# A change to a kernel

A Trainium2 kernel in raw Bass. Each change is traced through the code before it is run; then its result is given, and at the end why.

## The inputs

From the reference program:

~~~python
D_MODEL = 1024
BATCH = 1
SEQ = 1024
DEPTH = 1
DEC_BATCH = 8
DEC_SEQ = 16
PAST_LEN = 512
CHUNK = 64
N_MEM = 256
FOX_HEAD_DIM = 64
FOX_HEADS = D_MODEL // 128
FOX_WIDTH = FOX_HEADS * FOX_HEAD_DIM
POOL_WINDOWS = (2, 4, 8, 16)
POOL_GROUPS = 4
POOL_WIDTH = D_MODEL // 2
POOL_GROUP_DIM = POOL_WIDTH // POOL_GROUPS
POOL_HIST = 15
MEM_HEADS = 4
MEM_WIDTH = D_MODEL // 2
MEM_HEAD_DIM = MEM_WIDTH // MEM_HEADS
N_BRANCH = 3
D_FF = 4 * D_MODEL
Q_BLOCK = 128
EPS = 1e-6
FORGET_BIAS = 2.0
SPLIT_SIZES = (FOX_WIDTH, FOX_WIDTH, FOX_WIDTH, FOX_HEADS, POOL_WIDTH, MEM_WIDTH, N_BRANCH * D_MODEL)
IN_DIM = 3 * FOX_WIDTH + FOX_HEADS + POOL_WIDTH + MEM_WIDTH + N_BRANCH * D_MODEL
kernel_name = 'fox_pool_memory_hybrid_stream_step'
_drawn_inputs = setup_inputs
def setup_inputs(seed: int = 0) -> dict:
    key = jax.random.key(seed)
    ks = jax.random.split(key, 24)
    def nrm(k, shape, scale=1.0):
        return scale * jax.random.normal(k, shape, jnp.float32)
    D = D_MODEL
    return {
        'x_prompt': nrm(ks[0], (BATCH, SEQ, D)),
        'x_sample': nrm(ks[1], (DEC_BATCH, DEC_SEQ, D)),
        'mem_prompt': nrm(ks[2], (BATCH, N_MEM, D)),
        'cache_fox_k': nrm(ks[3], (DEPTH, DEC_BATCH, PAST_LEN, FOX_HEADS, FOX_HEAD_DIM)),
        'cache_fox_v': nrm(ks[4], (DEPTH, DEC_BATCH, PAST_LEN, FOX_HEADS, FOX_HEAD_DIM)),
        'cache_fox_logf': jax.nn.log_sigmoid(FORGET_BIAS + nrm(ks[5], (DEPTH, DEC_BATCH, PAST_LEN, FOX_HEADS), 0.5)),
        'cache_pool': nrm(ks[6], (DEPTH, DEC_BATCH, POOL_HIST, POOL_WIDTH)),
        'cache_mem_k': nrm(ks[7], (DEPTH, DEC_BATCH, N_MEM, MEM_HEADS, MEM_HEAD_DIM)),
        'cache_mem_v': nrm(ks[8], (DEPTH, DEC_BATCH, N_MEM, MEM_HEADS, MEM_HEAD_DIM)),
        'g_attn': 1.0 + nrm(ks[9], (DEPTH, D), 0.1),
        'w_in': nrm(ks[10], (DEPTH, D, IN_DIM), D ** -0.5),
        'b_f': FORGET_BIAS + nrm(ks[11], (DEPTH, FOX_HEADS), 0.1),
        'w_pool': nrm(ks[12], (DEPTH, POOL_GROUPS, POOL_GROUP_DIM, POOL_GROUP_DIM), POOL_GROUP_DIM ** -0.5),
        's_pool': 1.0 + nrm(ks[13], (DEPTH, POOL_WIDTH), 0.1),
        'g_mem': 1.0 + nrm(ks[14], (DEPTH, D), 0.1),
        'w_mkv': nrm(ks[15], (DEPTH, D, 2 * MEM_WIDTH), D ** -0.5),
        'w_br_fox': nrm(ks[16], (DEPTH, FOX_WIDTH, D), FOX_WIDTH ** -0.5),
        'w_br_pool': nrm(ks[17], (DEPTH, POOL_WIDTH, D), POOL_WIDTH ** -0.5),
        'w_br_mem': nrm(ks[18], (DEPTH, MEM_WIDTH, D), MEM_WIDTH ** -0.5),
        'w_out': nrm(ks[19], (DEPTH, D, D), D ** -0.5),
        'g_mlp': 1.0 + nrm(ks[20], (DEPTH, D), 0.1),
        'w_up': nrm(ks[21], (DEPTH, D, D_FF), D ** -0.5),
        'w_down': nrm(ks[22], (DEPTH, D_FF, D), D_FF ** -0.5),
        'g_final': 1.0 + nrm(ks[23], (D,), 0.1),
    }
def setup_inputs(seed=0):
    import zlib
    import numpy as np
    out = dict(_drawn_inputs(seed))
    spreads = {}
    factors = {}
    for name, (base, spread) in spreads.items():
        noise = np.random.default_rng([zlib.crc32(name.encode()), seed]).standard_normal(out[name].shape)
        drawn = base * np.exp(spread * noise) if base else spread * noise
        out[name] = __import__('jax').numpy.asarray(drawn.astype(out[name].dtype))
    for name, factor in factors.items():
        out[name] = (out[name] * factor).astype(out[name].dtype)
    return out
~~~

## The kernel

This version passes the check below. Parts that the changes do not touch are left out, as marked.

~~~python
from contextlib import ExitStack
from dataclasses import dataclass
import concourse.bass as bass
from concourse import mybir
ALU = mybir.AluOpType
ACT = mybir.ActivationFunctionType
F32 = mybir.dt.float32
F32R = mybir.dt.float32r
AX_X = mybir.AxisListType.X
P = 128
BIG = 2.0 ** 127
EPS = 1e-6
# ... lines 13 to 23 left out
def encoder_program(nc, x_prompt, x_sample, mem_prompt, cache_fox_k, cache_fox_v, cache_fox_logf, cache_pool,
# ... lines 25 to 29 left out
    SEQ = x_prompt.shape[1]
    NB, NQ = x_sample.shape[0], x_sample.shape[1]
    PAST = cache_fox_k.shape[2]
    FH, FD = cache_fox_k.shape[3], cache_fox_k.shape[4]
    MH, MD = cache_mem_k.shape[3], cache_mem_k.shape[4]
    NMEM = mem_prompt.shape[1]
# ... lines 36 to 40 left out
    BT = FW // P
    QT = SEQ // P
# ... lines 43 to 45 left out
    MT = NMEM // P
    ST = PAST // P
# ... lines 48 to 50 left out
    assert NB * NQ == P and FH * NQ == P and FW == PW == MH * MD == 512 and T == 3 * TB and SEQ == 1024
# ... lines 52 to 55 left out
    LAST = SEQ - 2 * TB
# ... lines 57 to 68 left out
    negc_p = nc.dram_tensor("negc_prompt", (FH // 2, 2 * SEQ), F32, kind="Internal").ap()
    negc_s = nc.dram_tensor("negc_sample", (NB * FH * NQ, PAST + NQ), F32, kind="Internal").ap()
    mem_kt = nc.dram_tensor("mem_kt", (P, MH, NMEM), F32, kind="Internal").ap()
    mem_q = nc.dram_tensor("mem_q", (P, MH, T), F32, kind="Internal").ap()
    o_fox = nc.dram_tensor("o_fox", (P, BT, SEQ), F32, kind="Internal").ap()
    o_mem = nc.dram_tensor("o_mem", (P, BT, SEQ), F32, kind="Internal").ap()
# ... lines 75 to 78 left out
    def add(kind, i, j=0, src=None, kt=KT, blocks=3, halves=None, hi=0):
        last = plan[-1] if plan else None
# ... lines 81 to 103 left out
    for p in range(BT):
# ... lines 105 to 108 left out
        add("vturn", p, halves=3, hi=3)
# ... lines 110 to 114 left out
    for h in range(MH):
        add("qm", h, src=win[:, :, C_QM + h * P:C_QM + (h + 1) * P])
# ... lines 117 to 128 left out
    at = {(s.kind, s.i, s.j): s for s in plan}
    over = {s.c: s.b + s.blocks for s in plan if s.c >= 0}
    beside = {}
    def put(where, *what):
        beside.setdefault(where, []).append(what)
    for n, what in enumerate(("neg", "plus", "logf", "scan", "turn", "tok", "cs")):
        put(("memkv", n + 1, 0, 0), "forget", what)
    for g in range(BT):
        put(("u", g + 1, 0, 0) if g + 1 < BT else ("q", 0, 0, 0), "pool", g)
    for p in range(BT):
# ... lines 139 to 144 stand in the diff
    for s in range(3 * NB + 1):
        put(where[3 + s], "sample", 0, s)
    for g in range(BT):
        put(where[9 + 3 * g], "refill", 0, g)
    put(where[28], "mem_parts", 0)
    where = [(k, 1, n, x) for n in range(KT) for k, w in (("gate", 6), ("br", 3)) for x in range(w)]
    for s in range(BT * QT + 2):
        put(where[7 + s], "mem", s)
    put(where[7 + BT * QT + 1], "first", 1, 0)
    put(where[7 + BT * QT + 2], "first", 1, 1)
    for s in range(3 * NB + 1):
        put(where[7 + BT * QT + 3 + s], "sample", 1, s)
    for g in range(BT):
        put(("gate", 2, 0, 1 + g), "refill", 1, g)
    for n in range(KT):
        put(("gate", 2, KT - 1, 5) if n == 0 else ("out", n - 1, 0, 5), "x_turn", n)
    put(("up", 0, 0, 1), "rstd")
    with ExitStack() as ctx:
# ... lines 163 to 168 left out
        def tensor(name, shape, at, dt=F32):
            size = 4
            for n in shape[1:]:
                size *= n
            assert at % 32 == 0 and at + size <= SIZE, (name, at, size)
            return nc.alloc_sbuf_tensor_at(name, shape, dt, offset=BASE + at)
        def parts(name, shape, at):
            size = 4
            for n in shape[1:]:
                size *= n
            return [tensor(f"{name}_hi", shape, at, F32R), tensor(f"{name}_lo", shape, at + size, F32R)]
        A_AT, X_AT, W_AT = 0, 8 * KT * T, 8 * KT * T + 8 * BT * T
        C_AT = W_AT + 6 * 4 * KT * P
        A = parts("act", [P, KT, T], A_AT)
        X = parts("branch", [P, BT, T], X_AT)
        x_raw = tensor("branch_raw", [P, BT, T], X_AT + 4 * BT * T)
        w_raw = [tensor(f"w_raw{k}", [P, KT, P], W_AT + 4096 * k) for k in range(2)]
        W = [parts(f"w{k}", [P, KT, P], W_AT + 8192 + 8192 * k) for k in range(2)]
        ident = tensor("ident", [P, P], C_AT)
# ... lines 188 to 198 left out
        R_AT = C_AT + 1920
        R2_AT = R_AT + 44544
        R3_AT = R_AT + 76800
# ... lines 202 to 206 left out
        ME = parts("memn", [P, KT, NMEM], X_AT)
        f_x, f_e, f_nl = [tensor(f"f_{n}", [FH, T], R2_AT + 4608 * k) for k, n in enumerate(("x", "e", "nl"))]
        f_zero = tensor("f_zero", [NB * FH, SEQ], R2_AT + 13824)
        f_c = tensor("f_c", [FH, SEQ], R2_AT + 17920)
# ... lines 211 to 219 left out
        UW = 16 + SEQ + NB * UL
        u_t = [tensor(f"u{k}", [P, UW], R_AT + 5184 * k) for k in range(3)]
        pooled = tensor("pooled", [P, T], R_AT + 15552)
        p_hist = tensor("pool_hist", [NB * HIST, PW], R_AT + 20160)
        wp_raw = tensor("wpool_raw", [P, BT, P], R_AT + 22208)
# ... lines 225 to 231 stand in the diff
        gate0 = tensor("gate0", [P, T], R_AT + 36864)
        prod0 = [tensor(f"prod0{k}", [P, TB], R_AT + 41472 + 1536 * k) for k in range(2)]
        fq = parts("fox_q", [P, SEQ], R2_AT)
# ... lines 235 to 244 stand in the diff
                  p=tensor("foxs_p", [P, PAST + NQ], R_AT + 41984), block=tensor("foxs_block", [P, 512], R_AT + 44096),
                  bias=tensor("foxs_bias", [P, PAST + NQ], R_AT + 46144), v=parts("foxs_v", [P, ST, 512], R_AT + 48256),
                  qpad=parts("foxs_qpad", [P, 4 * (P + 2 * NQ)], R_AT + 64640),
                  vnraw=tensor("foxs_vnraw", [NQ, 512], R_AT + 69760), vn=parts("foxs_vn", [NQ, 512], R_AT + 71808))
        mk_raw = tensor("mem_k_raw", [P, MH, NMEM], R_AT)
        mv_raw = tensor("mem_v_raw", [P, MT, 512], R_AT + 4096)
        mk = parts("mem_k", [P, MH, NMEM], R_AT + 8192)
        mv = parts("mem_v", [P, MT, 512], R_AT + 16384)
        mq_raw = [tensor(f"mem_q_raw{k}", [P, SEQ], R_AT + 24576 + 4096 * k) for k in range(2)]
        mq = [parts(f"mem_q{k}", [P, SEQ], R_AT + 32768 + 8192 * k) for k in range(2)]
        mp = [tensor(f"mem_p{k}", [P, NMEM], R_AT + 49152 + 1024 * k) for k in range(2)]
        mpt = parts("mem_pt", [P, MT, 2 * P], R_AT + 51200)
        mo = [tensor(f"mem_o{k}", [P, SEQ], R_AT + 55296 + 4096 * k) for k in range(2)]
        mqs_raw = tensor("mqs_raw", [P, BT, P], R_AT + 63488)
        MQS = parts("mqs", [P, BT, P], R_AT + 65536)
        sm = dict(kraw=tensor("mems_kraw", [P, MT, 512], R_AT), vraw=tensor("mems_vraw", [P, MT, 512], R_AT + 4096),
                  kt=parts("mems_kt", [P, 4, MT * P], R_AT + 8192), v=parts("mems_v", [P, MT, 512], R_AT + 16384),
                  p=tensor("mems_p", [P, MT * P], R_AT + 24576), pt=parts("mems_pt", [P, MT, P], R_AT + 25600),
                  om=tensor("mems_om", [P, 512], R_AT + 27648), block=tensor("mems_block", [P, 512], R_AT + 29696),
                  os=tensor("mems_os", [P, 4, P], R_AT + 69632),
                  qpad=parts("mems_qpad", [P, 4 * (P + NQ)], R_AT + 31744))
        gate1 = tensor("gate1", [P, T], R3_AT + 1536)
        prod1 = [tensor(f"prod1{k}", [P, TB], R3_AT + 6144 + 1536 * k) for k in range(2)]
        prev = [tensor(f"prev{k}", [P, TB], R3_AT + 9216 + 1536 * k) for k in range(3)]
        M = parts("merge", [P, KT, T], R_AT)
        H = tensor("h", [P, KT, T], X_AT)
        E_AT = R_AT + 8 * KT * T
# ... lines 272 to 274 left out
        ones = tensor("ones", [P, P], E_AT + 16896)
        AC = [parts(f"ff{k}", [P, CH, T], R_AT + 8 * CH * T * k) for k in range(2)]
# ... lines 277 to 294 left out
        fs = group("forget", "neg", "exp", "plus", "ln", "logf", "neg_logf", "turned", "tok", "cache_in", "new_in",
# ... lines 296 to 301 left out
        at_s = group("at", "s_over", "s_read", "negmax", "exp", "recip", "p_ready", "t_over", "pt_hi", "pt_lo",
# ... lines 303 to 311 left out
        ou = group("out", "xtok_in0", "xtok_in1", "turned", "x", "hg_hi", "hg_lo", "sq", "acc", "ones", "summed",
# ... lines 313 to 318 left out
        def emptied(eng, b):
            eng.wait_ge(bank_free[b % 3], b // 3 + 1)
# ... lines 321 to 324 left out
        def tok_use(kind, i, j):
            return {"memturn": i, "kturn": 2 * MH + 6 * i + j, "vturn": 2 * MH + 6 * i + 3 + j,
                    "qm": 2 * MH + 6 * BT + 3 * i + j}[kind]
# ... lines 328 to 356 left out
        UNITS, PAIRS = 16 * BT, 8 * BT
# ... lines 358 to 360 left out
        def turned_tiles():
            return ps[:, 2:4, :].rearrange("p a (x q) -> p (a x) q", q=P)
        def pooled_view(u):
            return u[:, 16 + SEQ:UW].rearrange("p (b t) -> p b t", b=NB)
# ... lines 365 to 383 left out
        samples = [Samples(sf, True, ST, FH, QS, 0, heads_flat(cache_fox_k), heads_flat(cache_fox_v)),
# ... lines 385 to 388 left out
        def _(sp):
# ... lines 390 to 413 left out
            def forget(what):
# ... lines 415 to 418 left out
                if what == "scan":
                    sp.wait_ge(fs["neg_logf"], 1)
                    for i in range(NB):
                        sp.dma_start(f_ext[i * FH:(i + 1) * FH, PAST:PAST + NQ],
                                     f_nl[:, SEQ + i * NQ:SEQ + (i + 1) * NQ]).then_inc(fs["new_in"], 16)
                if what == "tok":
                    sp.wait_ge(fs["c"], 1)
                    sp.dma_start(negc_p.rearrange("a (b s) -> (a b) s", b=2), f_c[:]).then_inc(fs["c_stored"], 16)
                    sp.wait_ge(fs["tok"], 1)
# ... lines 428 to 435 left out
            def load_negc(p):
                if p:
                    sp.wait_ge(at_s["s_read"], 16 * p)
                else:
                    finished(sp, at["mix", BT - 1, 0].b + 2)
# ... lines 441 to 444 left out
            def load_keys(a, i):
                if a.base + i:
                    sp.wait_ge(sa["kt_over"], 4 * (a.base + i))
                sp.dma_start(a.b["kraw"][:], a.kd[i]).then_inc(sa["k_in"], 16)
# ... lines 449 to 451 left out
                sp.dma_start(a.b["vraw"][:], a.vd[i]).then_inc(sa["v_in"], 16)
                if a.new:
                    sp.dma_start(sf["vnraw"][:], vs_out[i * NQ:(i + 1) * NQ, :]).then_inc(sa["vn_in"], 16)
            def load_bias(i):
                if i:
# ... lines 457 to 468 stand in the diff
                        load_bias(0)
                        load_values(samples[0], 0)
            def sample(k, s):
                a = samples[k]
                i, part = divmod(s, 3)
                if part == 1 and a.new and i + 1 < NB:
                    load_bias(i + 1)
                if part == 2 and i + 1 < NB:
                    load_values(a, i + 1)
                    if i + 2 < NB:
                        load_keys(a, i + 2)
                if a.new and s == 3 * NB - 3:
# ... lines 481 to 487 left out
                    for h in range(2):
                        sp.dma_start(mq_raw[h][:], mem_q[:, h, 0:SEQ]).then_inc(me[f"q_in{h}"], 16)
            def mem_parts():
                sp.wait_ge(sa["pv_over"], NB)
                sp.dma_start(mqs_raw[:], mem_q[:, :, SEQ:T]).then_inc(me["in"], 16)
            def mem(s):
                if s % QT == 4 and s // QT + 2 < MH and s < M_UNITS:
                    h = s // QT + 2
                    sp.wait_ge(me["q_lo"], h - 1)
                    sp.dma_start(mq_raw[h % 2][:], mem_q[:, h, 0:SEQ]).then_inc(me[f"q_in{h % 2}"], 16)
# ... lines 498 to 501 left out
                if s == 18:
                    sp.wait_ge(me["lo"], 3)
                    load_keys(samples[1], 0)
                    load_values(samples[1], 0)
            def refill(k):
                last = at["br", BRANCH.index(1) if k == 0 else 1, KT - 1]
                finished(sp, last.b + 2)
                sp.wait_ge(at_s["o_stored"], 16 * (BT + k * MH))
                for g in range(BT):
                    sp.dma_start(x_raw[:, g, 0:SEQ], (o_mem if k else o_fox)[:, g, :]).then_inc(xr["in"], 16)
            def beside_sp(what, *args):
                if what == "forget":
                    forget(*args)
                elif what == "fox":
                    fox(*args)
                elif what == "first" and args[1] == 1:
                    load_keys(samples[args[0]], 1)
# ... lines 519 to 524 left out
            def load_xtok(n):
                if n >= 2:
                    sp.wait_ge(ou["turned"], n - 1)
                elif n == 1:
                    emptied(sp, at["br", 2, KT - 1].b + 2)
                cs = slice(n * P, (n + 1) * P)
                sp.dma_start(xtok[n % 2][:, 0:QT, :], xp_rows[:, :, cs]).then_inc(ou[f"xtok_in{n % 2}"], 16)
                sp.dma_start(xtok[n % 2][:, QT, :], xs_rows[:, cs]).then_inc(ou[f"xtok_in{n % 2}"], 16)
            for s in plan[1:]:
# ... lines 534 to 540 stand in the diff
                    if s.kind == "q" and s.i and x == 0:
                        load_negc(s.i)
                    if s.kind == "mix" and s.i == BT - 1 and x == 2:
                        load_negc(0)
                    if s.kind == "out" and x == 0 and s.i + 1 < KT:
                        load_xtok(s.i + 1)
# ... lines 547 to 559 left out
                    if s.kind == "memturn" and s.i % 2 == 0:
                        emptied(sp, at["memkv", s.i, 0].b)
                        sp.dma_start(mem_kt[:, s.i // 2, :], kst[0][:]).then_inc(kst_stored, 16)
                    if s.kind in ("memturn", "kturn", "vturn") or s.kind == "qm" and x % 2:
                        j = x // 2 if s.kind == "qm" else x
                        n = tok_use(s.kind, s.i, j)
                        buf, stored = tok[n % 2], tok_stored[n % 2]
# ... lines 567 to 571 left out
                        elif s.kind == "qm":
# ... lines 573 to 579 left out
                    if s.kind == "br" and s.i < 2:
                        i = 3 * s.j + x
                        if s.i == 0:
                            emptied(sp, s.b + x)
# ... lines 584 to 609 left out
        def _(pool):
            step = [0]
            def then_next(ins):
                step[0] += 1
                ins.then_inc(consts_step, 1)
                pool.wait_ge(consts_step, step[0])
            nc.gpsimd.memset(eps_t[:], EPS)
            then_next(nc.gpsimd.memset(ident[:], 0.0))
            nc.gpsimd.affine_select(out=ident[:], in_=ident[:], compare_op=ALU.not_equal, fill=1.0, base=0,
                                    pattern=[[-1, P]], channel_multiplier=1).then_inc(consts_made, 1)
            for t in range(16):
                nc.gpsimd.memset(cnt_col[:, t:t + 1], 1.0 / (t + 1))
            nc.gpsimd.memset(ones[:], 1.0)
            nc.gpsimd.memset(f_m3[:], 1.0)
            nc.gpsimd.memset(f_m4[:], 1.0)
            then_next(nc.gpsimd.memset(f_cm[:], 0.0))
            nc.gpsimd.affine_select(out=f_cm[:], in_=f_cm[:], compare_op=ALU.is_ge, fill=-BIG, base=0,
                                    pattern=[[-1, P]], channel_multiplier=1)
            nc.gpsimd.affine_select(out=f_m3[:], in_=f_m3[:], compare_op=ALU.is_equal, fill=0.0, base=0,
                                    pattern=[[-NQ, NB], [-1, NQ]], channel_multiplier=1)
            then_next(nc.gpsimd.affine_select(out=f_m4[:], in_=f_m4[:], compare_op=ALU.is_ge, fill=0.0,
                                              base=0, pattern=[[-NQ, NB], [-1, NQ]], channel_multiplier=1))
# ... lines 632 to 641 left out
                pool.wait_ge(sa["block_step"], n + 2)
                nc.gpsimd.affine_select(out=view, in_=view, compare_op=ALU.is_ge, fill=0.0, base=NQ - 1,
                                        pattern=[[NQ, a.heads], [0, 512 // a.heads]],
                                        channel_multiplier=-1).then_inc(sa["block"], 1)
            pool.wait_ge(at_s["s_over"], UNITS)
            for k in range(2):
                pool.wait_ge(prod_stored[k], 16 * 3 * KT // 2)
            head_blocks(samples[0])
            pool.wait_ge(me["q_lo"], MH)
            head_blocks(samples[1])
        @block.tensor
        def _(pe):
            def forget_block(s, j):
                if j == 0:
                    pe.wait_ge(w_lo[0], 1)
                pe.wait_ge(xn["done"], 3 * j + 3)
                for t in range(KT):
# ... lines 659 to 663 left out
            for t in range(NT + MT):
# ... lines 665 to 667 left out
                for k in range(KT):
                    last = nc.tensor.transpose(norm_banks(t)[:, k, :], xs[t % 3][:, k * P:(k + 1) * P], ident[:])
# ... lines 670 to 673 left out
            def forget(what):
                if what != "turn":
                    return
                pe.wait_ge(fs["logf"], 1)
                for t in range(NT):
                    last = nc.tensor.transpose(ps[:, 0, t * FH:(t + 1) * FH], f_x[:, t * P:(t + 1) * P],
                                               ident[0:FH, 0:FH])
                last.then_inc(fs["turned"], 1)
                pe.wait_ge(fs["cache_in"], 16 * ST)
                for t in range(ST):
                    last = nc.tensor.transpose(ps[0:NB * FH, 1, t * P:(t + 1) * P], f_cache[:, t, :], ident[:])
                last.then_inc(fs["cache_turned"], 1)
            def pool_turn(g):
                if g == 0:
                    pe.wait_ge(po["hist_in"], 16)
                    for k in range(BT):
                        last = nc.tensor.transpose(ps[:, 2, k * P:k * P + NB * HIST], p_hist[:, k * P:(k + 1) * P],
                                                   ident[0:NB * HIST, 0:NB * HIST])
# ... lines 692 to 695 left out
                for x in range(2):
                    last = nc.tensor.transpose(ps[:, 3, x * P:(x + 1) * P], u_f[:, x * P:(x + 1) * P], ident[:])
                last.then_inc(po["tail_t"], 1)
            def fox(p, s):
                n = 16 * p
                def scores(u):
                    h, i = divmod(u, QT)
# ... lines 703 to 715 left out
                def values(u):
                    j = (n + u) // 2
                    pe.wait_ge(at_s["pt_lo"], n + u + 1)
                    if j:
                        pe.wait_ge(at_s["o_done"], j)
                    blocks = u % QT + 1
                    for x in range(blocks):
                        lo = P if x == blocks - 1 else 0
                        for c, (a, z) in enumerate(COMBOS):
                            last = nc.tensor.matmul(ps[:, 4, lo:2 * P], fv[a][:, x, :],
                                                    fpt[z][:, x, lo:2 * P], start=(x == 0 and c == 0),
                                                    stop=(x == blocks - 1 and c == 2))
                    last.then_inc(at_s["pv_over"], 1)
                def turn(u):
                    pe.wait_ge(at_s["p_ready"], n + u + 1)
# ... lines 731 to 746 stand in the diff
                    pe.wait_ge(sa["k_in"], 16 * (c + 1))
                    if i == 0 and a.new:
                        pe.wait_ge(at_s["s_read"], UNITS)
                    elif i == 0:
                        pe.wait_ge(at_s["exp"], UNITS + M_UNITS)
                for j in (2 * part, 2 * part + 1):
                    if 4 * c + j >= 2:
                        pe.wait_ge(sa["kt_lo"], 4 * c + j - 1)
                    for t in range(a.tiles):
                        last = nc.tensor.transpose(ps[:, j % 2, t * P:(t + 1) * P],
                                                   a.b["kraw"][:, t, j * P:(j + 1) * P], ident[:])
                    last.then_inc(sa["kt_over"], 1)
            def sample(k, s):
                a, (i, part) = samples[k], divmod(s, 3)
                c, b = a.base + i, a.b
                def scores():
# ... lines 763 to 769 left out
                    elif a.new:
                        pe.wait_ge(at_s["pt_lo"], UNITS)
                    else:
                        pe.wait_ge(at_s["pt_lo"], UNITS + M_UNITS)
                    for j in range(4):
                        for n, (x, y) in enumerate(COMBOS):
# ... lines 776 to 779 left out
                            if a.new:
                                last = nc.tensor.matmul(ps[:, 3, 0:NQ], stat, KS[y][:, j, i * NQ:(i + 1) * NQ],
                                                        start=first, stop=end)
                    last.then_inc(sa["s_over"], 1)
                def values():
                    pe.wait_ge(sa["pt_lo"], c)
                    pe.wait_ge(sa["v_lo"], c)
                    for n, (x, y) in enumerate(COMBOS):
                        for t in range(a.tiles):
                            end = n == 2 and t == a.tiles - 1 and not a.new
                            last = nc.tensor.matmul(ps[:, 4, :], b["pt"][x][:, t, :], b["v"][y][:, t, :],
                                                    start=(n == 0 and t == 0), stop=end)
                        if a.new:
                            last = nc.tensor.matmul(ps[:, 4, :], b["pt"][x][0:NQ, a.tiles, :], b["vn"][y][:],
                                                    start=False, stop=(n == 2))
                    last.then_inc(sa["pv_over"], 1)
# ... lines 796 to 805 left out
                def turn():
                    pe.wait_ge(sa["p_ready"], c + 1)
                    if i:
                        pe.wait_ge(sa["om"], c)
                    if i and a.new:
                        pe.wait_ge(sa["o_done"], c)
                    elif a.new:
                        pe.wait_ge(at_s["o_done"], PAIRS)
                    elif i == 0:
                        pe.wait_ge(at_s["o_done"], PAIRS + M_PAIRS)
                    for t in range(a.tiles):
                        last = nc.tensor.transpose(ps[:, 4, t * P:(t + 1) * P], b["p"][:, t * P:(t + 1) * P], ident[:])
                    if a.new:
                        last = nc.tensor.transpose(ps[0:NQ, 3, P:2 * P], b["p"][:, a.tiles * P:a.width()], ident[:])
                    last.then_inc(sa["pt_over"], 1)
                if part == 0:
                    if i < NB:
                        scores()
                    if i:
                        values()
# ... lines 826 to 832 left out
                else:
                    turn()
                    if i + 1 < NB:
                        turn_keys(a, i + 1, 1)
            def mem(s):
                def scores(u):
                    h, i = divmod(u, QT)
# ... lines 840 to 843 left out
                    if u >= 2:
                        pe.wait_ge(at_s["exp"], UNITS + u - 1)
                    for c, (a, z) in enumerate(COMBOS):
                        last = nc.tensor.matmul(ps[:, u % 2, 0:NMEM], mq[h % 2][a][:, i * P:(i + 1) * P], mk[z][:, h, :],
                                                start=(c == 0), stop=(c == 2))
                    last.then_inc(at_s["s_over"], 1)
                def values(u):
                    h, j = u // QT, u // 2
                    pe.wait_ge(at_s["pt_lo"], UNITS + u + 1)
                    if j:
                        pe.wait_ge(at_s["o_done"], PAIRS + j)
                    else:
                        pe.wait_ge(sa["om"], NB)
                    for x in range(MT):
                        for c, (a, z) in enumerate(COMBOS):
                            last = nc.tensor.matmul(ps[:, 4, 0:2 * P], mv[a][:, x, h * P:(h + 1) * P],
                                                    mpt[z][:, x, :], start=(x == 0 and c == 0),
                                                    stop=(x == MT - 1 and c == 2))
                    last.then_inc(at_s["pv_over"], 1)
                def turn(u):
                    pe.wait_ge(at_s["p_ready"], UNITS + u + 1)
                    pe.wait_ge(at_s["pt_lo"], UNITS + u)
                    for x in range(MT):
                        last = nc.tensor.transpose(ps[:, 2, x * P:(x + 1) * P], mp[u % 2][:, x * P:(x + 1) * P], ident[:])
                    last.then_inc(at_s["t_over"], 1)
                if s < M_UNITS:
                    scores(s)
                if s >= 3 and s % 2:
                    values(s - 2)
                if 1 <= s <= M_UNITS:
                    turn(s - 1)
            def x_turn(n):
# ... lines 876 to 878 left out
                for t in range(NT):
                    last = nc.tensor.transpose(ps[:, t // 3, t % 3 * P:(t % 3 + 1) * P], xtok[n % 2][:, t, :], ident[:])
                last.then_inc(ou["turned"], 1)
            def rstd_sums():
                pe.wait_ge(ou["acc"], 3 * (KT - 1))
                pe.wait_ge(ou["x"], KT)
                for j in range(3):
                    last = nc.tensor.matmul(ps[:, j, 0:TB], ones[:], acc[:, cols(j)], start=True, stop=True)
                last.then_inc(ou["summed"], 1)
            def beside_pe(what, *args):
# ... lines 889 to 892 left out
                elif what == "fox":
                    fox(*args)
                elif what == "first":
                    turn_keys(samples[args[0]], 0, args[1])
# ... lines 897 to 904 left out
            def product(s, x, moving, kt=KT, width=TB):
                per = s.halves // s.blocks
                j, part = divmod(x, per)
# ... lines 908 to 910 left out
                if part == 0:
                    emptied(pe, b - 3)
# ... lines 913 to 919 left out
            def turned(s, x):
                b = s.b + x
                emptied(pe, b - 3)
                dst = bank(b)
                if s.kind == "memturn":
                    emptied(pe, at["memkv", s.i, 0].b)
                    for t in range(MT):
                        last = nc.tensor.transpose(dst[:, t * P:(t + 1) * P], kst[s.i % 2][:, t * P:(t + 1) * P], ident[:])
                elif s.kind == "vturn":
                    emptied(pe, at["v", s.i, 0].b + x)
                    for t in range(3):
                        last = nc.tensor.transpose(dst[:, t * P:(t + 1) * P], vf[:, (3 * x + t) * P:(3 * x + t + 1) * P],
                                                   ident[:])
                else:
                    emptied(pe, at["k", s.i, 0].b + x)
                    for t in range(3):
                        tile = 3 * x + t
                        for n in range(2):
                            keys = fk[n][:, tile * P:(tile + 1) * P] if tile < QT else KS[n][:, s.i, :]
# ... lines 939 to 941 left out
            def mixed(s, x):
# ... lines 943 to 945 left out
                emptied(pe, s.b + x - 3)
# ... lines 947 to 950 left out
            for s in plan[1:]:
                for x in range(s.halves):
# ... lines 953 to 955 left out
                    if s.kind == "memkv":
                        product(s, x, ME, width=NMEM)
                    elif s.kind in ("memturn", "kturn", "vturn"):
# ... lines 959 to 961 left out
                    elif s.kind == "br":
                        if s.j == 0 and s.i == 0:
                            for k in range(3):
                                emptied(pe, at["mix", BT - 1, 0].b + k)
# ... lines 966 to 985 left out
            for t in range(NT):
                emptied(pe, end.b + t // 3)
                if t >= 2:
                    pe.wait_ge(fin["y"], t - 1)
                for n in range(KT):
                    last = nc.tensor.transpose(norm_banks(t)[:, n, :], H[:, n, t * P:(t + 1) * P], ident[:])
                last.then_inc(fin["turned"], 1)
        @block.scalar
        def _(act):
# ... lines 995 to 1027 left out
            def exponent(u, src, dst, scale):
                if u < UNITS:
                    act.wait_ge(at_s["s_read"], u + 1)
                else:
                    act.wait_ge(at_s["negmax"], u - UNITS + 1)
                    if u - UNITS >= 2:
                        act.wait_ge(at_s["t_over"], u - 1)
                bias = col(MX if u < UNITS else NM, u)
                nc.scalar.activation(dst, src, ACT.Exp, bias=bias, scale=scale,
                                     accum_out=col(SUM, u)).then_inc(at_s["exp"], 1)
            def turned_parts(u, dst, blocks):
                act.wait_ge(at_s["t_over"], u + 1)
                if u % 2 == 0 and u:
                    act.wait_ge(at_s["pv_over"], u // 2)
                nc.scalar.activation(dst[0][:, 0:blocks, u % 2 * P:(u % 2 + 1) * P], turned_tiles()[:, 0:blocks, :],
                                     ACT.Copy).then_inc(at_s["pt_hi"], 1)
            def normalise(u, p):
# ... lines 1045 to 1057 stand in the diff
                act.wait_ge(me["in"], 48)
                nc.scalar.activation(mk[0][:], mk_raw[:], ACT.Copy).then_inc(me["hi"], 1)
                queries_hi(0)
                nc.scalar.activation(mv[0][:], mv_raw[:], ACT.Copy).then_inc(me["hi"], 1)
                nc.scalar.activation(MQS[0][:], mqs_raw[:], ACT.Copy).then_inc(me["hi"], 1)
            def queries_hi(h):
                act.wait_ge(me[f"q_in{h % 2}"], 16 * (h // 2 + 1))
                if h >= 2:
                    act.wait_ge(at_s["s_over"], UNITS + QT * (h - 1))
                nc.scalar.activation(mq[h % 2][0][:], mq_raw[h % 2][:], ACT.Copy).then_inc(me["q_hi"], 1)
            def mem(s):
                u = UNITS + s
                if s < M_UNITS:
                    exponent(u, ps[:, s % 2, 0:NMEM], mp[s % 2][:], M_SCALE)
                if 1 <= s <= M_UNITS:
                    turned_parts(u - 1, mpt, MT)
                if s < M_UNITS:
                    normalise(u, mp[s % 2][:])
# ... lines 1076 to 1087 left out
            def sample(k, s):
                a, (i, part) = samples[k], divmod(s, 3)
                c, b = a.base + i, a.b
                p = b["p"][:, 0:a.width()]
                def out():
                    act.wait_ge(sa["ot_over"], c)
                    src = ps[:, 3, 256:256 + 4 * NQ].rearrange("p (j q) -> p j q", q=NQ)
                    if a.new:
                        nc.scalar.activation(X[0][:, :, SEQ + (i - 1) * NQ:SEQ + i * NQ], src,
# ... lines 1097 to 1136 left out
            def refill(k, g):
                if g == 0:
                    act.wait_ge(xr["in"], 16 * BT * (k + 1))
                nc.scalar.activation(X[0][:, g, 0:SEQ], x_raw[:, g, 0:SEQ], ACT.Copy).then_inc(xr["hi"], 1)
                if k and g == BT - 1:
                    act.wait_ge(sa["o_done"], 2 * NB)
                    nc.scalar.activation(X[0][:, :, SEQ:T], sm["os"][:], ACT.Copy).then_inc(xr["hi"], 1)
# ... lines 1144 to 1148 left out
            def beside_act(what, *args):
# ... lines 1150 to 1153 left out
                elif what == "fox":
                    fox(*args)
                elif what == "first":
                    keys_hi(samples[args[0]], 0, args[1])
# ... lines 1158 to 1167 left out
            def leave(s, j):
                b, width = s.b + j, min(TB, SEQ - j * TB)
                src = bank(b)[:, 0:TB]
                free = bank_free[b % 3]
                if s.kind == "out":
                    emptied(act, b)
# ... lines 1174 to 1183 left out
                if s.kind == "up":
                    i = 3 * (CH * s.i + s.j) + j
                    emptied(act, b)
# ... lines 1187 to 1194 left out
                if s.kind == "gate" and s.i < 2:
                    if j == 2:
                        emptied(act, b)
# ... lines 1198 to 1203 left out
                if s.kind == "memkv":
                    if s.i >= 2:
                        finished(act, at["memturn", s.i - 2, 0].b)
                        if s.i % 2 == 0:
                            act.wait_ge(kst_stored, 16 * (s.i // 2))
                    nc.scalar.activation(kst[s.i % 2][:], src[:, 0:NMEM], ACT.Copy).then_inc(free, 1)
                elif s.kind in ("memturn", "kturn"):
# ... lines 1211 to 1214 left out
                    nc.scalar.activation(tok[n % 2][:, 0:w, :], src[:, 0:w * P].rearrange("p (t c) -> p t c", c=P),
# ... lines 1216 to 1218 left out
                elif s.kind == "qm":
                    n = tok_use(s.kind, s.i, j)
                    tok_free(act, n)
                    nc.scalar.activation(tok[n % 2][:].rearrange("p t c -> p (t c)"), src,
# ... lines 1223 to 1238 left out
                elif s.kind in ("q", "k"):
                    dst, rest, scale = (fq, QS, FD ** -0.5) if s.kind == "q" else (fk, KS, 1.0)
# ... lines 1241 to 1247 left out
                elif s.kind == "vturn":
# ... lines 1249 to 1290 left out
        def _(dve):
            dve.wait_ge(consts_made, 1)
            nc.vector.tensor_copy(ident_r[:], ident[:])
            def scaled(t):
                dve.wait_ge(xn["rooted"], t + 1)
                nc.vector.reciprocal(col(NM, t), col(RC, t)).then_inc(xn["recip"], 1)
# ... lines 1297 to 1328 left out
            def forget(what):
                if what == "neg":
                    emptied(dve, plan[0].b + 2)
# ... lines 1332 to 1345 left out
                if what == "scan":
                    dve.wait_ge(fs["neg_logf"], 1)
                    dve.wait_ge(fs["zero"], 1)
                    nc.vector.tensor_tensor_scan(f_c[:], f_nl[:, 0:SEQ], f_zero[0:FH, :], 0.0, ALU.add,
                                                 ALU.add).then_inc(fs["c"], 1)
                if what == "tok":
                    dve.wait_ge(fs["turned"], 1)
                    nc.vector.tensor_copy(f_tok[:].rearrange("p t h -> p (t h)"), ps[:, 0, 0:NT * FH]).then_inc(fs["tok"], 1)
# ... lines 1354 to 1362 left out
            def pool_means(g):
# ... lines 1364 to 1372 left out
                emptied(dve, at["u", g, 0].b + 2)
# ... lines 1374 to 1384 left out
                nc.vector.scalar_tensor_tensor(out=pooled[:, w:SEQ], in0=src[:, 16 + w:16 + SEQ], scalar=1.0 / w,
                                               in1=raw[:, 16 + w:16 + SEQ], op0=ALU.mult, op1=ALU.subtract)
                nc.vector.scalar_tensor_tensor(out=pooled[:, SEQ:T].rearrange("p (b q) -> p b q", b=NB),
# ... lines 1388 to 1398 left out
            def reciprocal(u):
                dve.wait_ge(at_s["exp"], u + 1)
                nc.vector.reciprocal(col(RC, u), col(SUM, u)).then_inc(at_s["recip"], 1)
            def turned_parts(u, dst, blocks):
                cs = slice(u % 2 * P, (u % 2 + 1) * P)
                dve.wait_ge(at_s["pt_hi"], u + 1)
                nc.vector.tensor_tensor(dst[1][:, 0:blocks, cs], turned_tiles()[:, 0:blocks, :],
                                        dst[0][:, 0:blocks, cs].bitcast(F32), ALU.subtract).then_inc(at_s["pt_lo"], 1)
# ... lines 1407 to 1431 stand in the diff
                                          ps[r, 4, 0:2 * P]).then_inc(at_s["o_done"], 1)
            def mem_parts():
                for n, (dst, src) in enumerate(((mk, mk_raw), (mv, mv_raw), (MQS, mqs_raw))):
                    dve.wait_ge(me["hi"], n + 1)
                    nc.vector.tensor_tensor(dst[1][:], src[:], dst[0][:].bitcast(F32), ALU.subtract).then_inc(me["lo"], 1)
                    if n == 0:
# ... lines 1438 to 1442 left out
            def mem(s):
                u = UNITS + s
                if s < M_UNITS:
                    dve.wait_ge(at_s["s_over"], u + 1)
                    nc.vector.tensor_reduce(col(MX, u), ps[:, s % 2, 0:NMEM], AX_X, ALU.max).then_inc(at_s["max"], 1)
                    dve.wait_ge(at_s["max"], s + 1)
                    nc.vector.tensor_scalar(col(NM, u), col(MX, u), -M_SCALE, None, ALU.mult).then_inc(at_s["negmax"], 1)
                    reciprocal(u)
                if 1 <= s <= M_UNITS:
                    turned_parts(u - 1, mpt, MT)
                if s >= 3 and s % 2:
                    h, i = divmod(s - 2, QT)
# ... lines 1455 to 1479 left out
            def first(k, part):
                a = samples[k]
# ... lines 1482 to 1493 left out
            def sample(k, s):
                a, (i, part) = samples[k], divmod(s, 3)
# ... lines 1496 to 1503 left out
                def out():
                    if a.new:
                        dve.wait_ge(sa["o_hi"], c)
                        cs = slice(SEQ + (i - 1) * NQ, SEQ + i * NQ)
# ... lines 1508 to 1528 left out
                if part == 0 and i < NB:
                    dve.wait_ge(sa["exp"], c + 1)
                    nc.vector.reciprocal(col(RC, c), col(SUM, c)).then_inc(sa["recip"], 1)
# ... lines 1532 to 1556 left out
            def refill(k, g):
                n = k * BT + g + 1
                dve.wait_ge(xr["hi"], n)
                nc.vector.tensor_tensor(X[1][:, g, 0:SEQ], x_raw[:, g, 0:SEQ], X[0][:, g, 0:SEQ].bitcast(F32),
                                        ALU.subtract).then_inc(xr["lo"], 1)
                if k and g == BT - 1:
                    dve.wait_ge(xr["hi"], n + 1)
                    nc.vector.tensor_tensor(X[1][:, :, SEQ:T], sm["os"][:], X[0][:, :, SEQ:T].bitcast(F32),
                                            ALU.subtract).then_inc(xr["lo"], 1)
            def rstd_recip():
                for j in range(3):
                    dve.wait_ge(ou["rooted"], j + 1)
                    nc.vector.reciprocal(rstd[:, cols(j)], rstd[:, cols(j)]).then_inc(ou["rstd"], 1)
            def beside_dve(what, *args):
# ... lines 1571 to 1574 left out
                elif what == "fox":
                    fox(*args)
# ... lines 1577 to 1588 left out
            def leave(s, j):
                b, width = s.b + j, min(TB, SEQ - j * TB)
                src = bank(b)[:, 0:TB]
                free = bank_free[b % 3]
                if s.kind in ("q", "k"):
                    dst, rest, scale = (fq, QS, FD ** -0.5) if s.kind == "q" else (fk, KS, 1.0)
# ... lines 1595 to 1606 left out
                elif s.kind == "vturn":
# ... lines 1608 to 1611 left out
                    nc.vector.tensor_copy(tok[n % 2][:].rearrange("p t c -> p (t c)"), src).then_inc(tok_full, 1)
# ... lines 1613 to 1625 left out
                elif s.kind == "br":
# ... lines 1627 to 1639 left out
                    emptied(dve, b)
# ... lines 1641 to 1660 left out
                elif s.kind == "up":
# ... lines 1662 to 1667 left out
                    emptied(dve, b)
# ... lines 1669 to 1687 left out
            for t in range(NT):
                dve.wait_ge(fin["rooted"], t + 1)
                nc.vector.reciprocal(col(NM, t), col(RC, t)).then_inc(fin["recip"], 1)
# ... lines 1691 to 1717 left out
~~~

## The check

Each version is built for the chip and then run in the instruction-level simulator with its race detector on. The run must end, and the outputs must be finite and agree with the reference within bounds. A version can fail by a data race, a semaphore race, a deadlock, NaN or inf, wrong values, a read of memory that it has not written, or a refusal by the build. The simulator fills memory that was never written with NaN and refuses most reads of bytes that still belong to an earlier tile.

## Change 1, to the kernel above

~~~diff
--- before.py
+++ after.py
@@ -139,6 +139,7 @@
         where = [(k, 0, 2 * p + n, x) for n in range(2) for k, w in (("gate", 6), ("br", 3)) for x in range(w)]
         for s in range(18):
             put(where[s], "fox", p, s)
+        put(("q", p + 1, 0, 0) if p + 1 < BT else ("qm", 0, 0, 0), "fox", p, 18)
     where = [("qm", h, 0, x) for h in range(MH) for x in range(6)] + [("gate", 1, 0, x) for x in range(6)]
     put(where[1], "first", 0, 0)
     put(where[2], "first", 0, 1)
@@ -225,7 +226,7 @@
         wp = parts("wpool", [P, BT, P], R_AT + 24256)
         p_tail = tensor("pool_tail", [P, 2, PW], R_AT + 28352)
         u_f = tensor("pool_uf", [P, 2 * P], R_AT + 32448)
-        fp = [tensor(f"fox_p{k}", [P, SEQ], R_AT + 4096 * k) for k in range(2)]
+        fp = [tensor(f"fox_p{k}", [P, SEQ], R_AT + (4096 * k if k < 2 else 73728)) for k in range(3)]
         fpt = parts("fox_pt", [P, QT, 2 * P], R_AT + 8192)
         negc = tensor("fox_negc", [P, 2, SEQ], R_AT + 24576)
         fo = tensor("fox_o", [P, SEQ], R_AT + 32768)
@@ -235,10 +236,10 @@
         fk = parts("fox_k", [P, SEQ], R2_AT + 8192)
         fv = parts("fox_v", [P, QT, P], R2_AT + 16384)
         vf = tensor("fox_vf", [P, T], R2_AT + 24576)
-        tok = [tensor(f"tok{k}", [P, 3, P], R3_AT + 1536 * k) for k in range(2)]
-        kst = [tensor(f"kst{k}", [P, NMEM], R3_AT + 3072 + 1024 * k) for k in range(2)]
-        QS = parts("qs", [P, BT, P], R3_AT + 5120)
-        KS = parts("ks", [P, BT, P], R3_AT + 9216)
+        tok = [tensor(f"tok{k}", [P, 3, P], R3_AT + 1920 + 1536 * k) for k in range(2)]
+        kst = [tensor(f"kst{k}", [P, NMEM], R3_AT + 4992 + 1024 * k) for k in range(2)]
+        QS = parts("qs", [P, BT, P], R3_AT + 7040)
+        KS = parts("ks", [P, BT, P], R3_AT + 11136)
         sf = dict(kraw=tensor("foxs_kraw", [P, ST, 512], R_AT), vraw=tensor("foxs_vraw", [P, ST, 512], R_AT + 8192),
                   kt=parts("foxs_kt", [P, 4, ST * P], R_AT + 16384), om=tensor("foxs_om", [P, 512], R_AT + 32768),
                   pt=parts("foxs_pt", [P, ST + 1, P], R_AT + 36864),
@@ -457,12 +458,13 @@
                     sp.wait_ge(sa["s_read"], i)
                 sp.dma_start(sf["bias"][:], negc_s[i * FH * NQ:(i + 1) * FH * NQ, :]).then_inc(sa["bias_in"], 16)
             def fox(p, s):
-                if s == 17:
+                if s == 17 and p == BT - 1:
+                    sp.wait_ge(at_s["t_over"], UNITS)
+                    load_keys(samples[0], 0)
+                if s == 18:
                     sp.wait_ge(at_s["o_done"], 8 * (p + 1))
                     sp.dma_start(o_fox[:, p, :], fo[:]).then_inc(at_s["o_stored"], 16)
                     if p == BT - 1:
-                        sp.wait_ge(at_s["t_over"], UNITS)
-                        load_keys(samples[0], 0)
                         sp.wait_ge(at_s["pv_over"], PAIRS)
                         n = tok_use("vturn", BT - 1, 2)
                         sp.wait_ge(tok_stored[n % 2], tok_sent[n] + 32)
@@ -534,7 +536,7 @@
                 for x in range(s.halves):
                     if x == 0 and s.c >= 0:
                         load_weights(sp, s.c + 2)
-                    if s.kind == "qm" and s.i == 0 and x == 0:
+                    if s.kind == "qm" and s.i == 0 and x == 1:
                         refill(0)
                     if s.kind == "gate" and s.i == 2 and s.j == 0 and x == 0:
                         refill(1)
@@ -731,16 +733,16 @@
                     if n + u:
                         pe.wait_ge(at_s["pt_lo"], n + u)
                     for x in range(u % QT + 1):
-                        last = nc.tensor.transpose(turned_tiles()[:, x, :], fp[u % 2][:, x * P:(x + 1) * P], ident[:])
+                        last = nc.tensor.transpose(turned_tiles()[:, x, :], fp[(n + u) % 3][:, x * P:(x + 1) * P], ident[:])
                     last.then_inc(at_s["t_over"], 1)
-                if s == 0:
-                    emptied(pe, at["vturn", p, 0].b + 2)
                 if s < 16:
                     scores(s)
-                if s >= 3 and s % 2:
-                    values(s - 2)
-                if 1 <= s <= 16:
-                    turn(s - 1)
+                if s >= 4 and s % 2 == 0:
+                    if s == 4:
+                        emptied(pe, at["vturn", p, 0].b + 2)
+                    values(s - 3)
+                if 2 <= s <= 17:
+                    turn(s - 2)
             def turn_keys(a, i, part):
                 c = a.base + i
                 if part == 0:
@@ -1045,13 +1047,17 @@
                 act.wait_ge(at_s["recip"], u + 1)
                 nc.scalar.activation(p, p, ACT.Copy, scale=col(RC, u)).then_inc(at_s["p_ready"], 1)
             def fox(p, s):
-                u, n = 16 * p + s, (s % QT + 1) * P
-                if s < 16:
-                    exponent(u, fp[s % 2][:, 0:n], fp[s % 2][:, 0:n], -1.0)
+                u = 16 * p + s
+                def p_of(x):
+                    return fp[x % 3][:, 0:(x % QT + 1) * P]
                 if 1 <= s <= 16:
-                    turned_parts(u - 1, fpt, (s - 1) % QT + 1)
-                if s < 16:
-                    normalise(u, fp[s % 2][:, 0:n])
+                    normalise(u - 1, p_of(u - 1))
+                if s < 16 and s % 2 == 0:
+                    exponent(u, p_of(u), p_of(u), -1.0)
+                if 2 <= s <= 17:
+                    turned_parts(u - 2, fpt, (u - 2) % QT + 1)
+                if s < 16 and s % 2:
+                    exponent(u, p_of(u), p_of(u), -1.0)
             def mem_parts():
                 act.wait_ge(sa["ot_over"], NB)
                 act.wait_ge(sa["v_lo"], NB)
@@ -1407,25 +1413,26 @@
             def fox(p, s):
                 u, i = 16 * p + s, s % QT
                 n = (i + 1) * P
+                if 1 <= s <= 16:
+                    reciprocal(u - 1)
                 if s < 16:
                     if s == 0:
                         dve.wait_ge(at_s["negc_in"], 16 * (p + 1))
                     dve.wait_ge(at_s["s_over"], u + 1)
-                    if u >= 2:
-                        dve.wait_ge(at_s["t_over"], u - 1)
+                    if u >= 3:
+                        dve.wait_ge(at_s["t_over"], u - 2)
                     nc.vector.memset(PAD, 0.0)
-                    nc.vector.tensor_tensor_reduce(out=fp[s % 2][:, 0:n],
+                    nc.vector.tensor_tensor_reduce(out=fp[u % 3][:, 0:n],
                                                    in0=ps[:, 0:2, :].rearrange("p a c -> p (a c)")[:, 0:n],
                                                    in1=negc[:, s // QT, 0:n], scale=-1.0, scalar=3.0e38, op0=ALU.add,
                                                    op1=ALU.min, accum_out=col(MX, u)).then_inc(at_s["s_read"], 1)
-                    reciprocal(u)
-                if 1 <= s <= 16:
-                    turned_parts(u - 1, fpt, (s - 1) % QT + 1)
-                if s >= 3 and s % 2:
-                    h, i = divmod(s - 2, QT)
-                    j = (u - 2) // 2
+                if 2 <= s <= 17:
+                    turned_parts(u - 2, fpt, (u - 2) % QT + 1)
+                if s >= 4 and s % 2 == 0:
+                    h, i = divmod(s - 3, QT)
+                    j = (u - 3) // 2
                     dve.wait_ge(at_s["pv_over"], j + 1)
-                    if s == 3 and p:
+                    if s == 4 and p:
                         dve.wait_ge(at_s["o_stored"], 16 * p)
                     r = slice(FD * h, FD * (h + 1))
                     nc.vector.tensor_copy(fo[r, (i - 1) * P:(i + 1) * P],
~~~

### Trace

1. Hunks in order.
 - Plan: a nineteenth fox slot, `"fox", p, 18`, is put beside `q p+1` or `qm 0`.
 - `fp` gets a third buffer at `R_AT + 73728`.
 - `tok`, `kst`, `QS`, `KS` each move up by 1920 bytes.
 - SP fox: the key load stays at s == 17, the `fo` store goes to 18, `refill(0)` goes to x == 1.
 - PE fox: the transposes lag by two slots, the values by three, with `fp[(n + u) % 3]`. The `vturn` wait moves to s == 4.
 - ACT fox: normalise lags by one and the turned parts by two.
 - DVE fox: the reciprocal lags by one, `t_over` is waited at u - 2, and the `fo` copy starts at s == 4.

2. Does the delayed schedule deadlock at the start? For p = 0, s = 0, PE issues scores(0), DVE reduces into fp[0] and ACT exponentiates. At s = 1, DVE's `reciprocal(0)` waits `exp` 1, made by ACT in slot 0. ACT's normalise(0) waits `recip` 1, which DVE issues before its own slot-1 wait. At s = 2, PE's turn(0) waits `p_ready` 1, from ACT slot 1. ACT turned_parts(0) waits `t_over` 1, and DVE turned_parts(0) waits `pt_hi` 1. The chain has no cycle.

3. Middle trip, s = 4. PE's values(1) waits `pt_lo` 2; DVE made that in slot 3 with turned_parts(1). Turn(2) then waits `pt_lo` 2 and `p_ready` 3. ACT turned_parts(2) waits `pv_over` 1, which values(1) gives earlier in that PE slot. DVE copies pair 0 after `pv_over` 1, with h, i = 0, 1 and j = 0. At p = 1, s = 4, j = (20 - 3)//2 = 8, the expected first pair of p = 1.

4. Rotation by three: is fp[u % 3] overwritten too soon? DVE at u = 3 waits `t_over` 1, so turn(0) has finished with fp[0]. At u = 16 it waits `t_over` 14, and fp[1] last held u = 13. PE, ACT and DVE all use the global index modulo 3, so the p boundary is consistent.

5. Last trip. At s = 17, PE does turn(15), giving `t_over` 64; SP waits exactly UNITS = 64 before loading `foxs_kraw` over fp[0] and fp[1] (R_AT to R_AT + 8192). At s = 18, PE does values(15), DVE copies j = 31, and `o_done` reaches 32 = 8 * 4. SP then stores `fo` and loads values after `pv_over` 32. ACT has no work at 18, since both its guards fail. `refill(0)` waits `o_stored` 64 and now sits one step after slot 18, which sits at `qm 0, x = 0`; if it had stayed at x = 0 its order against the beside work would be at issue. That closes.

6. The `vturn` wait moved to s == 4 guards `fv`, first read in values(1) at s == 4. `fq` and `fk` come from earlier banks, and PE's later products already wait on `b - 3`. Whether the vturn leave of p + 1 waits for `pv_over` is in left-out lines, but PE issues values(15) at the q slot, ahead of the vturn transposes that feed that leave.

7. Bytes of fp[2]. With KT = 8 and T = 1152, R2_AT = R_AT + 44544, so `vf` spans R_AT + 69120 to 73728. fp[2] spans 73728 to 77824. `tok` now begins at 76800 + 1920 = 78720, so these do not meet. `foxs_vn` spans 71808 to 75904 and overlaps fp[2]; the last use of fp[2] is u = 62, covered by the wait for `t_over` 64 before the sample loads.

8. Bytes of the moved tensors, relative to R_AT: `tok` 78720 to 81792, `kst` 81792 to 83840, `QS` 83840 to 87936. `KS` has two parts of 4 * 128 * 4 = 2048 bytes: hi 87936 to 89984, lo 89984 to 92032. The old KS ended at 90112.

9. What lives above 90112? `E_AT = R_AT + 8 * KT * T = R_AT + 73728`, and `ones = tensor("ones", [P, P], E_AT + 16896)` spans R_AT + 90624 to 91136. The old KS stopped 512 bytes short, and `prev` ends at R3_AT + 13824 = R_AT + 90624, exactly where `ones` starts. So `ones` was held clear of every printed neighbour. The new `KS_lo` contains it entirely, at byte offsets 640 to 1152: elements 160 to 287, meaning columns 32 to 127 of block 1 and 0 to 31 of block 2.

10. Is `ones` rewritten before its use? The only printed write is Pool's `nc.gpsimd.memset(ones[:], 1.0)` in the constants prologue. The "k" leaves for i = 1 and 2 write `KS_lo` over it later. Its read is `nc.tensor.matmul(ps[:, j, 0:TB], ones[:], acc[:, cols(j)], start=True, stop=True)` in `rstd_sums`. Lines 632 to 641 of the Pool program are left out and cannot be checked for a second memset.

11. Consequence. `ones` then holds key remainders after the float32r split, of either sign and perhaps 1e-4. `acc` holds sums of squares. Each output partition sums 128 signed products, so roughly half come out negative, around 1e-2 in size. Divided by 1024 that is about 1e-5, larger than EPS = 1e-6. The root that increments `ou["rooted"]` then takes negative arguments and gives NaN, which goes into rstd and the outputs.

12. Space sum in bytes. W_AT = 73728 + 36864 = 110592, C_AT = 135168, R_AT = 137088. The new KS ends at 229120; `ones` ended at 228224. 224 KiB is 229376, leaving 256 bytes for BASE. SIZE and BASE are in left-out lines, so a refusal by `assert at + size <= SIZE` stays possible but is not shown.

13. Could it be reported as a race instead? The KS_lo write and the PE read of `ones` are far apart and joined through bank semaphores. DVE's `consts_made` wait comes before the `ones` memset in Pool order, but DVE later waits `fs["zero"]`, whose incrementer is not printed. An unordered write pair is possible, not shown.

14. Weighing. The fox pipeline itself closes. The certain fault is `ones` under `KS_lo`; it should first surface as NaN from the root of a negative sum, with merely wrong values, a refusal for space or a race report as less likely forms.

Verdict before the run: it produces NaN or inf (chance of passing: 8 in 100).

### Result

The version read memory that it had not written, or went out of bounds.

~~~text
RuntimeError: Attempt to read data for sbuf tensor ones_196 (id: 154) accessed memory that's potentially conflicting with
  - ks_lo_129 (line 175, 
~~~

## Trying a fix

Steps 8 to 11 already found this: the message's `ones_196` is the tensor at R_AT + 90624 to 91136, and `ks_lo_129` is the moved `KS` low part, 89984 to 92032. The simulator refuses the read before any NaN; the message is cut after its line 175.

~~~diff
--- before.py
+++ after.py
@@ -237,8 +237,8 @@
         fv = parts("fox_v", [P, QT, P], R2_AT + 16384)
         vf = tensor("fox_vf", [P, T], R2_AT + 24576)
-        tok = [tensor(f"tok{k}", [P, 3, P], R3_AT + 1920 + 1536 * k) for k in range(2)]
-        kst = [tensor(f"kst{k}", [P, NMEM], R3_AT + 4992 + 1024 * k) for k in range(2)]
-        QS = parts("qs", [P, BT, P], R3_AT + 7040)
-        KS = parts("ks", [P, BT, P], R3_AT + 11136)
+        tok = [tensor(f"tok{k}", [P, 3, P], R3_AT + 1024 + 1536 * k) for k in range(2)]
+        kst = [tensor(f"kst{k}", [P, NMEM], R3_AT + 4096 + 1024 * k) for k in range(2)]
+        QS = parts("qs", [P, BT, P], R3_AT + 6144)
+        KS = parts("ks", [P, BT, P], R3_AT + 10240)
         sf = dict(kraw=tensor("foxs_kraw", [P, ST, 512], R_AT), vraw=tensor("foxs_vraw", [P, ST, 512], R_AT + 8192),
                   kt=parts("foxs_kt", [P, 4, ST * P], R_AT + 16384), om=tensor("foxs_om", [P, 512], R_AT + 32768),
@@ -274,5 +274,5 @@
         acc = tensor("h_acc", [P, T], E_AT + 9216)
         sq = [tensor(f"h_sq{k}", [P, TB], E_AT + 13824 + 1536 * k) for k in range(2)]
-        ones = tensor("ones", [P, P], E_AT + 16896)
+        ones = tensor("ones", [P, P], E_AT + 17408)
         AC = [parts(f"ff{k}", [P, CH, T], R_AT + 8 * CH * T * k) for k in range(2)]
         rstd = tensor("rstd", [P, T], E_AT + 9216)
~~~

With a shift of 1024, `tok` starts at 77824 where fp[2] ends, and `KS` ends at 91136 where `ones` now starts. `ones` ends at 91648, or 228736 with R_AT, below the 229120 the build accepted. Risks are an unprinted tensor above 91136 and `gate1`, which now covers `tok0` as well as `tok1`; the failing layout had that overlap too and still reached the read of `ones`. A pass is likely. Chance of passing: 77 in 100.

The patched version passed the check.

The pass confirms that giving `ones` bytes apart from `KS` cures the fault; the patched version was not run on a chip. It cures the fault by placement, adds no wait and keeps the delayed schedule and fp[2], giving up only 896 bytes of the shift. "now covers `tok0`" is loose: `gate1` starts at 78336, so it takes all but the first 512 bytes of that buffer. The space above 91136 was a guess at left-out lines, and the pass bears it out.

## Why change 1 failed

A constant filled once in the prologue and read late must own its bytes from the fill to its last read; the checker refuses most reads of bytes written last under another tensor. Before the change, a gap of 512 bytes between the end of `KS` and `ones` kept them apart, with no wait involved. A chip would be harmed too: `ones` would hold key remainders, and the sums behind `rstd` would be wrong (not run).

The trace in hindsight. The trace found the right fault and predicted the wrong form. Steps 8 to 10 decided it, and their figures recount correctly. Step 14 is false where it says the fault "should first surface as NaN from the root of a negative sum": the run stopped earlier, at the read of `ones`. Step 11's sizes ("perhaps 1e-4", "around 1e-2") were guesses and no run shows them. Step 5 is false in a detail where it says "both its guards fail": ACT's `fox` has four guards, and all four fail at s == 18, so ACT indeed has no work there. Step 10 rested on left-out Pool lines; the message shows that no later fill restored `ones` before the read. Step 12's possible refusal for space is settled: the failing version built, and the buffers that the patch moves end lower, at 228736 against 229120. Step 13's possible race was not reported in the failing run, which stopped at the refused read; the patched version keeps the early fill, at bytes clear of `KS`, and passes.

To carry over. When a change shifts hand-placed buffers, work out the new start and end of each in bytes and compare the range with every tensor whose contents must survive its writes, above all constants filled once in the prologue and read late. If a moved buffer is written over such bytes and they are not filled again before their read, expect the checker, which refuses most such reads, to stop at the read of the foreign bytes, before any value computed from them shows.
